# A change to a kernel

A Trainium2 kernel in Tile. Each change is traced through the code before it is run; then its result is given, and at the end why.

## The inputs

From the reference program:

~~~python
D_MODEL = 1024
BATCH = 1
SEQ = 512
DEPTH = 2
N_META = 16
CHUNK = 64
EPS = 1e-6
HG_HEADS = 4
HG_DIM = 128
HG_WIDTH = HG_HEADS * HG_DIM
RET_HEADS = 4
RET_DK = 32
RET_DV = 64
RET_QK_WIDTH = RET_HEADS * RET_DK
RET_V_WIDTH = RET_HEADS * RET_DV
ROPE_BASE = 10000.0
LRU_WIDTH = 256
LRU_BLOCKS = 4
LRU_BLOCK = LRU_WIDTH // LRU_BLOCKS
LRU_CONV = 4
LRU_C = 8.0
D_MIX = HG_WIDTH + RET_V_WIDTH + LRU_WIDTH
IN_SIZES = (HG_WIDTH, HG_WIDTH, HG_WIDTH, HG_WIDTH,
            RET_QK_WIDTH, RET_QK_WIDTH, RET_V_WIDTH, RET_V_WIDTH,
            LRU_WIDTH, LRU_WIDTH)
IN_COLS = sum(IN_SIZES)
IN_SPLITS = tuple(int(s) for s in np.cumsum(IN_SIZES)[:-1])
D_FF = 2816
FFN_CONV = 3
N_MIXERS = 2
N_ATTN_LAYERS = (DEPTH + 1) // 2
N_GMLP_LAYERS = DEPTH // 2
DIFF_HEADS = 8
DIFF_HEAD_DIM = D_MODEL // DIFF_HEADS // 2
DIFF_V_DIM = 2 * DIFF_HEAD_DIM
DIFF_QK_WIDTH = DIFF_HEADS * 2 * DIFF_HEAD_DIM
DIFF_V_WIDTH = DIFF_HEADS * DIFF_V_DIM
Q_BLOCK = 128
GMLP_GROUPS = 8
def setup_inputs(seed=0):
    out = dict(first_inputs(seed))
    for name, value in second_inputs(seed + 1).items():
        if name != "x":
            out[name + "_2"] = value
    return out
def setup_inputs(seed=0):
    import zlib
    import numpy as np
    out = dict(_drawn_inputs(seed))
    spreads = {}
    factors = {'lru_gate_a_b': 6.231, 'lru_gate_i_b': 4.59}
    for name, (base, spread) in spreads.items():
        noise = np.random.default_rng([zlib.crc32(name.encode()), seed]).standard_normal(out[name].shape)
        drawn = base * np.exp(spread * noise) if base else spread * noise
        out[name] = __import__('jax').numpy.asarray(drawn.astype(out[name].dtype))
    for name, factor in factors.items():
        out[name] = (out[name] * factor).astype(out[name].dtype)
    return out
~~~

## The kernel

This version passes the check below. Parts that the changes do not touch are left out, as marked.

~~~python
import math
from contextlib import ExitStack, contextmanager
import numpy as np
import concourse.bass as bass
import concourse.tile as tile
from concourse import mybir
F32 = mybir.dt.float32
F32R = mybir.dt.float32r
AF = mybir.ActivationFunctionType
ALU = mybir.AluOpType
AX = mybir.AxisListType
PSUM = bass.MemoryType.PSUM
P = 128
D = 1024
KD = D // P
# ... lines 16 to 24 left out
PGROUPS = ((0, 2), (2, 4), (4, 7), (7, 11))
# ... lines 26 to 40 left out
W1_ORDER = _w1_order()
AOUT_ORDER = (4, 5, 6, 7, 0, 1, 2, 3)
_COLS = {}
def _layout_cols():
    n = 0
    for name, c in (
        [(f"{a}{l}", KD) for l in range(2) for a in ("norm_mix_g", "norm_ffn_g", "ffn1_norm", "mix_norm", "ffn2_norm")]
        + [("final_norm_g", KD)]
# ... lines 49 to 52 left out
        + [("q_norm", 1), ("k_norm", 1), ("subln", 1), ("lamq1", 1), ("lamk1", 1), ("lamq2", 1), ("lamk2", 1),
           ("gmlp_b_in", 16), ("gmlp_b_out", KD), ("ln_g", 16), ("ln_b", 16)]
# ... lines 55 to 58 left out
NCOLS = _layout_cols()
# ... lines 60 to 63 left out
class WStream:
# ... lines 65 to 72 left out
        self.items, self.parts = [], []
        self.slot_of, self.taken = {}, set()
        self.half_of, self.held = {}, {}
# ... lines 76 to 79 left out
    def item(self, ap, stage=None):
        self.items.append([ap, stage, 0])
        return len(self.items) - 1
    def part(self, key, src, n, a=0, sums=(), wide=False):
        for o, x, y in sums:
            for t in (o, x, y):
                self.items[t][2] += 1
        self.items[src][2] += 2
        self.parts.append((key, src, a, n, sums, wide))
    def add(self, key, ap, stage=None, wide=False):
        n = ap.shape[1]
        t = self.item(ap, stage)
        for a in range(0, n, n if wide else self.HALF):
            self.part(key, t, n if wide else min(n - a, self.HALF), a, (), wide)
# ... lines 94 to 99 left out
    def add_pair(self, key, quad, stage):
        st = {}
        def get(n, i):
            if n not in st:
                st[n] = self.item([quad[j] for j in i] if isinstance(i, tuple) else quad[i], stage)
            return st[n]
        def step(n):
            k = key + (n,)
            if n == 0:
                self.part(k, get("11", 0), 1024, 0, (), True)
            elif n == 1:
                self.part(k, get("s", (1, 2)), 1024, 0, (), True)
            elif n == 2:
                self.part(k, st["11"], 1024, 0, ((st["11"], st["11"], st["s"]),), True)
            elif n == 3:
                self.part(k, get("12", 3), 1024, 0, (), True)
            elif n == 4:
                self.part(k, get("21", (1, 0)), 1024, 0, (), True)
            elif n == 5:
                self.part(k, st["12"], 1024, 0, ((st["12"], st["12"], st["11"]),), True)
            else:
                self.part(k, get("22", 2), 1024, 0, (), True)
# ... lines 122 to 128 left out
    def close_stage(self):
        assert all(s < self.RAW for s in self.taken) and all(h < 2 * self.SPLIT for h in self.held)
        del self.raws[self.RAW:], self.his[self.SPLIT:], self.los[self.SPLIT:]
        self.stage = None
    def _oldest(self, free):
        return min(free, key=lambda x: self.used_at.get(x, -1))
    def _load(self, upto=None):
        while self.n_load < min(len(self.items), upto or len(self.items)):
            ap, stage, _ = self.items[self.n_load]
            own = stage is not None and stage == self.stage
# ... lines 139 to 142 left out
            s = min(extra or free, key=lambda x: self.used_at.get(("r", x), -1))
            self.taken.add(s)
            self.slot_of[self.n_load] = s
            if isinstance(ap, list):
# ... lines 147 to 165 left out
    def _hi(self):
        if self.n_hi >= len(self.parts):
            return False
        key, src, a, n, sums, wide = self.parts[self.n_hi]
        if any(t not in self.slot_of for t in [src] + [t for o in sums for t in o]):
            self._load()
            if any(t not in self.slot_of for t in [src] + [t for o in sums for t in o]):
                return False
        w = 1024 if wide else self.HALF
        own = self.stage is not None and self.items[src][1] == self.stage
# ... lines 176 to 182 left out
        hs = min(free, key=lambda f: max(self.used_at.get(("h", h), -1) for h in f))
# ... lines 184 to 191 left out
        hi = self.his[hs[0] // 2][:, c:c + n]
        self.nc.scalar.activation(out=hi, in_=self._tile(src)[:, a:a + n], func=AF.Copy)
        self._drop(src)
# ... lines 195 to 197 left out
    def _lo(self):
        key, src, a, n, sums, wide = self.parts[self.n_lo]
        hs = self.half_of[self.n_lo]
        c = (hs[0] % 2) * self.HALF
        hi, lo = self.his[hs[0] // 2][:, c:c + n], self.los[hs[0] // 2][:, c:c + n]
        self.nc.vector.tensor_tensor(lo, self._tile(src)[:, a:a + n], hi.bitcast(F32), ALU.subtract)
        self._drop(src)
# ... lines 205 to 214 left out
    def prime(self, n=None):
        self._load(n)
    def prepare(self):
        self._ahead()
    def get(self, key):
        assert self.parts[self.i][0] == key, (key, self.parts[self.i][0])
        while self.i < len(self.parts) and self.parts[self.i][0] == key:
            self._ahead()
            while self.n_lo <= self.i:
                assert self.n_hi > self.n_lo, (key, self.parts[self.n_hi][0], self.taken)
                self._lo()
            i = self.i
            n, hs = self.parts[i][3], self.half_of.pop(i)
            c = (hs[0] % 2) * self.HALF
            self.i += 1
            yield self.his[hs[0] // 2][:, c:c + n], self.los[hs[0] // 2][:, c:c + n], n // P
            for h in hs:
                del self.held[h]
                self.age += 1
                self.used_at["h", h] = self.age
class Model:
    def __init__(self, tc, io):
        assert set(self.MERGE) == set(range(KD))
        self.tc, self.nc, self.io = tc, tc.nc, io
        self.pending_norm = None
        self.later = []
        self.rest = []
        self.n_s = 4
        self.slabwise = False
        self.budget = 0.0
        self.table, self.table_load, self.table_users = None, None, []
    def col(self, name, j=0):
        c, n = _COLS[name]
# ... lines 248 to 261 stand in the diff
            mybir.DependencyInfo(mybir.DependencyClass.NoSync, mybir.DependencyReason.DATA), reason="activation tables")
    def act(self, out, a, f, **k):
        want = TABLES.get(f)
        if want is not None and want != self.table:
            load = self.nc.scalar.preload_act_table_set(want)
            for i in self.table_users:
                self.after(load, i)
            self.table, self.table_load, self.table_users = want, load, []
        i = self.nc.scalar.activation(out=out, in_=a, func=f, **k)
        if want is not None:
            self.after(i, self.table_load)
            self.table_users.append(i)
    def mm(self, out, lhsT, rhs, start=True, stop=True, **k):
# ... lines 275 to 281 stand in the diff
    def unit(self, key, x, new=None, ps=None, first=True, final=True):
        if ps is None:
            ps = new() if new else self.new_g()
        parts = self.parts(ps)
        k, last = 0, self.ws.slabs(key) - 1
        for hi, lo, n in self.ws.get(key):
            for j in range(n):
                wh, wl = hi[:, j * P:(j + 1) * P], lo[:, j * P:(j + 1) * P]
                xh, xl = x(k)
                for ww, xx, a, b in (
                        (wh, xh, first and k == 0, False), (wh, xl, False, False), (wl, xh, False, final and k == last)):
                    for o, c in parts:
                        self.mm(o, ww, xx[:, c], start=a, stop=b)
                k += 1
                if self.slabwise:
                    self.advance(self.budget)
            if self.budget and k <= last and not self.slabwise:
                self.advance(self.budget)
        if self.pending_norm is not None:
            f, self.pending_norm = self.pending_norm, None
            f()
# ... lines 303 to 308 stand in the diff
            return t[:, 0, :] if self.T == T2 else t
        return self.psum.tile([P, 512], F32, tag="g", name="g", bufs=4)
    def new_g2(self):
        return self.new_s(), self.new_s()
    def new_s(self):
        return self.psum.tile([P, 512], F32, tag="s", name="s", bufs=self.n_s)
    def hv(self, k):
        return self.h[k][:, T1 - self.T:T1]
    def parts(self, ps):
        if self.T == T2:
            return [(ps, slice(0, T2))]
        n = self.T // 2
        a, b = ps if isinstance(ps, tuple) else (ps[:, 0, :], ps[:, 1, :])
        return [(a[:, 0:n], slice(0, n)), (b[:, 0:n], slice(n, 2 * n))]
# ... lines 323 to 333 left out
    STEPS = ((0, "a", True), (1, "c", True), (4, "a", False), (2, "b", True), (5, "a", False), (3, "c", False),
# ... lines 335 to 337 left out
    def slot(self, k, s, lo=False):
        n = self.T // 2
        if s < 4:
            t = (self.xlo if lo else self.xhi)[2 * k + s // 2]
            c = s % 2
        else:
            t = self.tx[k][{(4, 0): 0, (5, 0): 0, (4, 1): 2, (5, 1): 2, (6, 0): 1, (6, 1): 1}[s, int(lo)]]
            c = int(lo) if s == 6 else s - 4
        return t[:, c * n:(c + 1) * n]
    def slots(self, k, s, lo=False):
        n = self.T // 2
        t = (self.xlo if lo else self.xhi)[2 * k + s // 2] if s < 4 else self.tx[k][2 * int(lo)]
        return t[:, 0:2 * n]
    def prep_first(self, k, g, ng):
        n = self.T // 2
        a, b = self.hv(k)[:, 0:n], self.hv(k)[:, n:2 * n]
# ... lines 354 to 357 left out
        self.tt(d, a, b, ALU.subtract)
        self.act(self.slot(k, 0), a, AF.Copy, scale=ng)
        self.act(self.slot(k, 1), d, AF.Copy, scale=g)
        self.stt(self.slot(k, 0, True), a, ng, self.slot(k, 0).bitcast(F32), ALU.mult, ALU.subtract)
        self.stt(self.slot(k, 1, True), d, g, self.slot(k, 1).bitcast(F32), ALU.mult, ALU.subtract)
    def prep_second(self, k, g1, g2):
        n = self.T // 2
        h1, h2, t4 = self.hv(k), self.hv(k + 4), self.shared(12, name="t4")[:, 0:n]
        b2, t = (self.np.tile([P, T1], F32, tag=t, name="ops", bufs=1)[:, 0:2 * n] for t in ("nx", "nw"))
        self.act(b2, h2, AF.Copy, scale=g2)
        self.stt(t[:, n:2 * n], h1[:, n:2 * n], g1, b2[:, n:2 * n], ALU.mult, ALU.subtract)
        self.stt(t[:, 0:n], h1[:, 0:n], g1, t[:, n:2 * n], ALU.mult, ALU.subtract)
        self.act(self.slots(k, 4), t, AF.Copy)
        self.tt(t4, b2[:, 0:n], t[:, 0:n], ALU.subtract)
        self.tt(self.slots(k, 4, True), t, self.slots(k, 4).bitcast(F32), ALU.subtract)
        self.act(self.slot(k, 6), t4, AF.Copy)
        self.act(self.slots(k, 2), h2, AF.Copy, scale=g2)
        self.tt(self.slot(k, 6, True), t4, self.slot(k, 6).bitcast(F32), ALU.subtract)
    def prep_third(self, k, g2):
        self.stt(self.slots(k, 2, True), self.hv(k + 4), g2, self.slots(k, 2).bitcast(F32), ALU.mult, ALU.subtract)
    def prep_pair(self, m, gname, late=False):
        g = lambda j: self.col(gname, j)
        rest = []
        if m < 4:
            self.prep_first(m, g(m), self.ncols[:, _COLS[gname][0] + m:_COLS[gname][0] + m + 1])
        else:
            self.prep_second(m - 4, g(m - 4), g(m))
            rest.append(lambda: self.prep_third(m - 4, g(m)))
        rest.append(lambda: self.prep_sq(m))
# ... lines 387 to 391 left out
    def pair_step(self, key, n, ps):
        s, _, start = self.STEPS[n]
        w = self.T // 2
        for wh, wl, _ in self.ws.get(key + (n,)):
            for e in range(2):
                o = ps[:, e, 0:w]
                for k in range(4):
                    c = slice((4 * e + k) * P, (4 * e + k + 1) * P)
                    xh, xl = self.slot(k, s), self.slot(k, s, True)
                    self.mm(o, wh[:, c], xh, start and k == 0, False, skip_group_check=not start)
                    self.mm(o, wh[:, c], xl, False, False, skip_group_check=not start)
                    self.mm(o, wl[:, c], xh, False, k == 3, skip_group_check=not start)
# ... lines 404 to 407 left out
        if n == 4 and self.pending_norm is not None:
            f, self.pending_norm = self.pending_norm, None
            f()
        elif self.later:
            self.later.pop(0)()
    def xg(self, k):
        return self.xhi[k], self.xlo[k]
    def prep(self, k, gname):
        self.prep_x(k, gname)
# ... lines 417 to 423 stand in the diff
        if k == 0:
            self.act(self.ssq[:, 0:T], self.hv(k), AF.Square)
        else:
            self.act(sq[:, 0:T], self.hv(k), AF.Square)
            self.tt(self.ssq[:, 0:T], self.ssq[:, 0:T], sq[:, 0:T], ALU.add)
    def finish_norm(self):
        parts = self.parts(self.new_s() if self.T == T2 else (self.new_s(), self.new_s()))
        self.means(parts, self.ones_d, self.ssq[:, 0:self.T])
        self.rsqrt_parts(self.rstd, parts)
    def means(self, parts, ones, src):
        n = src.shape[1]
        hi, lo = (self.np.tile([P, T1], F32R, tag=t, name="nsplit", bufs=1)[:, 0:n] for t in ("nw", "nx"))
        self.split(src, hi, lo)
        for o, c in parts:
            self.mm(o, ones, hi[:, c], True, False)
            self.mm(o, ones, lo[:, c], False, True)
    def rsqrt_parts(self, out, parts):
        n = max(c.stop for _, c in parts)
        w = self.np.tile([P, T1], F32, tag="nw", name="nw", bufs=1)
        x = self.np.tile([P, T1], F32, tag="nx", name="nx", bufs=1)
        for o, c in parts:
            self.act(x[:, c], o, AF.Identity, scale=-0.5, bias=self.halfeps)
            self.act(out[:, c], o, AF.Ln, bias=self.eps)
        self.act(out[:, 0:n], out[:, 0:n], AF.Exp, scale=-0.5)
        self.act(w[:, 0:n], out[:, 0:n], AF.Square)
        self.tt(w[:, 0:n], w[:, 0:n], x[:, 0:n], ALU.mult)
        self.stt(out[:, 0:n], w[:, 0:n], 1.5, out[:, 0:n], ALU.add, ALU.mult)
    def units(self):
# ... lines 452 to 458 stand in the diff
            self.pair_units((0, l, 0), io["w1_up"][l], io["w1_down"][l])
        for l in range(DEPTH):
            self.pair_units((1, l, 1), io["w2a_up"][l], io["w2a_down"][l])
            if l == 0:
                for g in range(2):
                    for n, kind in enumerate("qkv"):
                        for kp in range(4):
                            ws.add((1, l, kind, g, kp), io["wa_in"][2 * n + g, kp])
                for half, order in enumerate((AOUT_ORDER, range(KD))):
                    for n in range(4):
                        t = ws.item(io["wa_out"][half, n])
                        for i in range(2):
                            ws.part((1, l, "aout", order[2 * n + i], half), t, 512, 512 * i)
            else:
                for n in range(4):
                    for kp in range(4):
                        ws.add((1, l, "gv", n, kp), io["wg_v"][n, kp])
                for half in range(2):
                    for j in range(8):
                        ws.add((1, l, "gu", half * 8 + j), io["wg_u"][half * 8 + j])
                    for m in range(KD):
                        ws.add((1, l, "gout", half, m), io["wg_out"][m, half])
            self.pair_units((1, l, 2), io["w2b_up"][l], io["w2b_down"][l])
    def pair_seq(self):
        seq = []
        for gi, (a, b) in enumerate(PGROUPS):
            for p in range(a, b):
                late = list(range(KD)) if gi and p == a else []
                for n in range(7):
                    seq.append(("step", p, n))
                    if n > 1 and late:
                        seq.append(("down", gi - 1, late.pop(0)))
                seq += [("down", gi - 1, m) for m in late]
        return seq + [("down", len(PGROUPS) - 1, m) for m in range(KD)]
    def pair_units(self, key, up, down):
        step = {}
        for what, n, m in self.pair_seq():
            if what == "step":
                if m == 0:
                    step[n] = self.ws.add_pair(key + ("pair", n), up[n], key)
                step[n](m)
            else:
                a, b = PGROUPS[n]
                self.ws.add(key + ("down", n, m), down[m][:, 2 * a * P:2 * b * P], key, wide=True)
    def run(self):
        tc, nc, io = self.tc, self.nc, self.io
        with ExitStack() as ctx:
            cp = ctx.enter_context(tc.tile_pool(name="const", bufs=1))
            hp = ctx.enter_context(tc.tile_pool(name="h", bufs=1))
            wp = ctx.enter_context(tc.tile_pool(name="w", bufs=1))
            self.np = ctx.enter_context(tc.tile_pool(name="norm", bufs=1))
            self.h = [hp.tile([P, T1], F32, name=f"h{k}") for k in range(KD)]
            self.xhi = [hp.tile([P, T1], F32R, name=f"xhi{k}") for k in range(KD)]
            self.xlo = [hp.tile([P, T1], F32R, name=f"xlo{k}") for k in range(KD)]
# ... lines 513 to 515 left out
            self.cols = cp.tile([P, NCOLS], F32, name="cols")
# ... lines 517 to 520 left out
            self.one_d = cp.tile([P, 1], F32, name="one_d")
            self.ident = cp.tile([P, P], F32, name="ident")
            self.perm = cp.tile([P, P], F32, name="perm")
            self.tri = cp.tile([P, P], F32, name="tri")
            self.neg = cp.tile([P, P], F32, name="neg")
            self.ws = WStream(nc, wp)
            self.units()
            self.T, self.block = T1, 1
# ... lines 529 to 540 stand in the diff
            nc.vector.memset(self.lneps, LNEPS)
            nc.gpsimd.memset(self.one_d, 1.0 / D)
            self.block1()
            self.T, self.block = T2, 2
            self.block2()
    def block1(self):
# ... lines 547 to 553 stand in the diff
            v = self.np.tile([P, T1], F32, tag="nx", name="nx", bufs=1)[:, 0:P]
            if n < 2:
                self.nc.vector.memset(v, 1.0 / (D, P)[n])
            else:
                self.nc.gpsimd.dma_start(v, self.io["sq"][4])
            self.act(t, v, AF.Copy)
        self.pending_norm = self.finish_norm
        for l in range(DEPTH):
            with tc.tile_pool(name="psm1", bufs=1, space=PSUM, reuse_waits="tile") as self.psum:
                self.mixer1(l)
            self.ffn1(l)
    def ffn1(self, l):
# ... lines 566 to 572 left out
        with self.ffn_pools() as fp:
# ... lines 574 to 579 left out
            self.ws.open_stage(key, fp, 4, 2)
            chain = {c: self.psum.tile([P, 2, 512], F32, name="chain" + c) for c in "acb"}
            ahead = {}
            first, second, both = slice(pad, pad + w), slice(pad + w, pad + n_in), slice(pad, pad + n_in)
            r = self.rstd
            def conv(p, f):
                y = []
                for e, kind in enumerate(("gate", "val")):
                    t, j = u[:, e, f, :], e * KF + 2 * p + f
                    y.append(fp.tile([P, T1], F32, tag="y" + kind, name="y", bufs=1 + e)[:, 0:n_out])
                    self.act(y[e], t[:, lead:lead + n_out], AF.Identity, scale=self.col(cw, 2 * 44 + j), bias=self.col(f"ffn_conv_b{l}", j))
                    self.stt(y[e], t[:, lead - 1:lead - 1 + n_out], self.col(cw, 44 + j), y[e], ALU.mult, ALU.add)
                    self.stt(y[e], t[:, lead - 2:lead - 2 + n_out], self.col(cw, j), y[e], ALU.mult, ALU.add)
# ... lines 593 to 596 left out
            for what, n, m in self.pair_seq():
                if what == "step":
# ... lines 599 to 603 left out
                    elif m == 3:
                        self.tt(u[:, :, 0, first], b, ev[0], ALU.subtract)
                    elif m == 4:
                        self.tt(u[:, :, 1, second], a, ev[1], ALU.subtract)
                    elif m == 5:
                        self.tt(u[:, :, 0, second], c, ev[2], ALU.subtract)
                        self.tt(u[:, :, 0, both], u[:, :, 0, both], self.each(r[:, 0:n_in]), ALU.mult)
                        conv(n, 0)
                    else:
                        self.tt(u[:, :, 1, second], u[:, :, 1, second], self.each(r[:, w:n_in]), ALU.mult)
                        self.tt(u[:, :, 1, first], a, self.each(r[:, 0:w]), ALU.mult)
                        conv(n, 1)
                        chain["a"], chain["b"] = chain["b"], chain["a"]
                else:
                    self.T = n_out
                    hm = self.hv(m)
# ... lines 620 to 628 left out
            self.ws.close_stage()
        self.n_s = 4
        self.pending_norm = self.finish_norm if nextg else self.finish_both
    @contextmanager
    def ffn_pools(self):
        with self.tc.tile_pool(name="psf", bufs=1, space=PSUM, reuse_waits="tile") as self.psum, \
                self.tc.tile_pool(name="ffn", bufs=1, reuse_waits="tile") as fp:
# ... lines 636 to 639 left out
    def down_unit(self, key, n, m, ghi, glo):
        for hi, lo, slabs in self.ws.get(key + ("down", n, m)):
            for c in self.token_parts():
                ps = self.new_s()[:, 0:c.stop - c.start]
                self.down_slabs(ps, c, n, hi, lo, 0, slabs, slabs, ghi, glo)
                yield ps, c
    def token_parts(self):
        T = self.T
        return [slice(0, T)] if T == T2 else [slice(0, T // 2), slice(T // 2, T)]
    def down_slabs(self, ps, c, n, hi, lo, a, b, slabs, ghi, glo):
        for k in range(a, b):
            wh, wl = hi[:, k * P:(k + 1) * P], lo[:, k * P:(k + 1) * P]
            xh, xl = (g[(PGROUPS[n][0] + k // 2) % 4][:, k % 2, c] for g in (ghi, glo))
            self.mm(ps, wh, xh, k == 0, False)
            self.mm(ps, wh, xl, False, False)
            self.mm(ps, wl, xh, False, k == slabs - 1)
    def down_ahead(self, key, n, places, ghi, glo):
        units = {}
        for m, place in enumerate(places):
            get = self.ws.get(key + ("down", n, m))
            hi, lo, slabs = next(get)
            parts = []
            for i, c in enumerate(self.token_parts()):
                ps = (self.new_s() if place is None else place[:, i, :])[:, 0:c.stop - c.start]
                self.down_slabs(ps, c, n, hi, lo, 0, slabs - 2, slabs, ghi, glo)
                parts.append((ps, c))
            units[m] = get, hi, lo, slabs, parts
        def rest(get, hi, lo, slabs, parts):
            for ps, c in parts:
                self.down_slabs(ps, c, n, hi, lo, slabs - 2, slabs, slabs, ghi, glo)
                yield ps, c
            assert next(get, None) is None
        return {m: rest(*u) for m, u in units.items()}
    def prep_both(self, m):
        hm, gf = self.hv(m), self.col("final_norm_g", m)
# ... lines 675 to 681 stand in the diff
        if m < 4:
            self.prep_first(m, g(m), self.ngains[:, m:m + 1])
        else:
            self.prep_second(m - 4, g(m - 4), g(m))
            self.prep_third(m - 4, g(m))
        for s, scale in ((self.ssq[:, 0:T2], 1.0), (self.ssq2, gf)):
            if m == 0:
                self.act(s, hm, AF.Square, scale=scale)
            else:
                sq = self.np.tile([P, T1], F32, tag="sq", name="sq", bufs=1)[:, 0:T2]
                self.act(sq, hm, AF.Square, scale=scale)
                self.tt(s, s, sq, ALU.add)
    def finish_both(self):
        r, t = self.rstd[:, 0:T2], self.ssq2
        r1 = self.np.tile([P, T1], F32, tag="sq", name="rstd1", bufs=1)[:, 0:T2]
        ps, ps2 = self.new_s(), self.new_s()
# ... lines 698 to 704 left out
        def stream(k):
            hm = self.hv(k)
            self.later.append(lambda: self.stt(hm, hm, self.col("final_norm_g", k), r1, ALU.mult, ALU.mult))
        for k in range(KD):
# ... lines 709 to 716 left out
    def ffn2(self, l, which, nextg):
# ... lines 718 to 720 left out
        with self.ffn_pools() as fp:
# ... lines 722 to 725 left out
            self.ws.open_stage(key, fp, 4, 2)
            chain = {c: self.psum.tile([P, 2, 512], F32, name="chain" + c) for c in "acb"}
            r = self.rstd[:, 0:T2]
            for what, n, m in self.pair_seq():
                if what == "step":
# ... lines 731 to 735 left out
                    elif m == 3:
                        self.tt(y[:, :, 0, 0:w], b, ev[0], ALU.subtract)
                    elif m == 4:
                        self.tt(y[:, :, 1, w:], a, ev[1], ALU.subtract)
                    elif m == 5:
                        self.tt(y[:, :, 0, w:], c, ev[2], ALU.subtract)
# ... lines 742 to 751 left out
                else:
                    hm = self.hv(m)
                    for ps, _ in self.down_unit(key, n, m, ghi, glo):
                        self.stt(hm, ps, 0.5, hm, ALU.mult, ALU.add)
                    if n == len(PGROUPS) - 1:
                        if nextg is None:
                            nc.sync.dma_start(self.io["out"][m], hm)
# ... lines 759 to 762 left out
            self.ws.close_stage()
        self.n_s = 4
        if nextg:
            self.pending_norm = self.finish_norm
    def start(self, gen, name):
        self.streams.append([gen, next(gen, None), name])
    def step(self, s):
        s[1] = next(s[0], None)
        if s[1] is None:
# ... lines 772 to 774 left out
    def advance(self, budget):
        for s in list(self.streams):
            first = True
            while s[1] is not None and self.ready(s):
                kind, cost = s[1][:2]
                if (kind == "T" and not first) or (budget <= 0 and cost > 0):
                    break
                budget -= cost
                first = False
                self.step(s)
    def until(self, *flag):
        while flag not in self.flags:
            assert self.streams
            self.advance(1000.0)
    def finish_streams(self):
        while self.streams:
# ... lines 791 to 802 stand in the diff
        self.act(e1, e1, AF.Exp)
        self.tt(m, e0, e1, ALU.add)
        self.nc.vector.reciprocal(r, m)
        self.tt(e0, e0, r, ALU.mult)
        self.tt(e1, e1, r, ALU.mult)
        self.tt(e1, e0, e1, ALU.add)
        self.tt(self.lbv, e1, e0, ALU.subtract)
        self.ts(self.lbm, self.lbv, -1.0, ALU.mult, 1.0, ALU.add)
        self.ts(e1, self.lbm, 1e-18, ALU.max)
        self.act(self.lbc1, e1, AF.Ln)
        self.c8, self.nc8 = p.tile([P, 4], F32, name="c8"), p.tile([P, 4], F32, name="nc8")
# ... lines 814 to 820 stand in the diff
        self.nc.vector.reciprocal(s, s)
        self.tt(s, s, e, ALU.mult)
        self.tt(s2, s, s, ALU.mult)
        self.nc.vector.memset(q, 1.0 / 17)
        for n in (15, 13, 11, 9, 7, 5, 3, 1):
            self.tt(q, q, s2, ALU.mult)
            self.ts(q, q, 1.0 / n, ALU.add)
        self.tt(q, q, s, ALU.mult)
        self.ts(lam, lam, -1.0, ALU.mult, 0.0, ALU.max)
        self.stt(self.nc8, q, 2.0, lam, ALU.mult, ALU.add)
        self.ts(self.nc8, self.nc8, 8.0, ALU.mult)
        self.ts(self.c8, self.nc8, -1.0, ALU.mult)
    MERGE = (0, 1, 2, 3, 6, 7, 4, 5)
    def mixer1(self, l):
        tc, nc, io = self.tc, self.nc, self.io
        self.streams = []
        self.flags = set()
        with ExitStack() as ctx:
            self.mx = mx = ctx.enter_context(tc.tile_pool(name="mix", bufs=1, reuse_waits="tile"))
            self.on = {k: mx.tile([P, T1], F32, tag="on", name="on", bufs=KD + 1) for k in self.MERGE}
            self.maskl = mx.tile([P, NMASK], F32, name="maskl")
            self.gw = mx.tile([P, 2, 2, P], F32, name="gw")
            nc.gpsimd.dma_start(self.maskl, io["maskl"])
            nc.gpsimd.memset(self.gw, 0.0)
            for b in range(4):
                r, c = (b % 2) * 64, b // 2
                nc.gpsimd.dma_start(self.gw[r:r + 64, :, c, r:r + 64], io["gatew"][l, b])
            raw = {}
            mhi, mlo, gated = {}, {}, []
            self.budget = 2.5
            n_out = T1 if l + 1 < DEPTH else TC
            late = slice(T1 - n_out, T1)
            for n, (kind, j, _) in enumerate(W1_ORDER):
                gate = kind in ("hg", "ly", "rg")
# ... lines 855 to 861 stand in the diff
                    t = mx.tile([P, T1], F32, tag="h" + kind, name="h" + kind, bufs=2)
                    self.scaled(t, 0, ps)
                    raw[kind] = t
                    if kind == "v":
                        if l == 0 and j == 0:
                            self.lb_setup()
                        self.start(self.hgrn(l, j, raw["f"], raw["q"], raw["v"]), f"head{j}")
                elif kind == "lx":
# ... lines 870 to 872 left out
                    raw[kind, j] = t
                    if j == 1:
                        self.start(self.lru(l, raw["lx", 0], raw["lx", 1]), "lru")
                elif kind in ("rq", "rk", "rv"):
                    t = mx.tile([P, T1], F32, tag=kind, name=kind, bufs=2 if kind == "rv" else 1)
                    self.tt(self.tv(t), self.pv(ps), self.tv(self.rstd), ALU.mult)
                    raw[kind, j] = t
                    if kind == "rv" and j == 1:
                        self.start(self.retention(l, raw["rq", 0], raw["rk", 0], raw["rv", 0], raw["rv", 1]), "ret")
                else:
                    t = mx.tile([P, T1], F32, tag="gate", name="gate", bufs=2)[:, 0:n_out]
                    self.tt(self.tv(t), self.pv(ps), self.tv(self.rstd, late.start), ALU.mult)
                    self.act(t, t, AF.Gelu_apprx_tanh if kind == "ly" else AF.Silu)
                    k = {"hg": 0, "rg": 4, "ly": 6}[kind] + j
                    self.until("on", k)
                    o = self.on[k][:, late]
                    if kind == "ly":
                        self.tt(o, o, t, ALU.mult)
                    else:
                        g = self.col(f"hg_norm_g{l}" if kind == "hg" else f"ret_norm_g{l}")
                        self.stt(o, o, g, t, ALU.mult, ALU.mult)
                    gated.append(k)
# ... lines 895 to 899 left out
            for m in range(KD):
                ps = self.unit((0, l, "out", m), lambda k: (mhi[self.MERGE[k]], mlo[self.MERGE[k]]))
                hm = self.hv(m)
                self.tt(self.tv(hm), self.pv(ps), self.tv(hm), ALU.add)
                self.prep_pair(m, f"norm_ffn_g{l}")
            self.pending_norm = self.finish_norm
    LEFT = ("hq", "hq", "hv", "hv", "K", "K", "Q", "Q")
    def merge(self, ks, mhi, mlo, late):
        for k in ks:
            mhi[k] = self.mx.tile([P, T1], F32R, tag=self.LEFT[len(mhi)], name="mhi", bufs=2)[:, late]
            mlo[k] = self.mx.tile([P, T1], F32R, tag="on", name="mlo", bufs=KD + 1)[:, late]
# ... lines 911 to 917 left out
    def hgrn(self, l, hd, z, q, v):
# ... lines 919 to 928 left out
        self.stt(K, z, 0.0, t, ALU.max, ALU.add)
        self.stt(z, z, 0.0, t, ALU.min, ALU.subtract)
# ... lines 931 to 933 left out
        else:
            self.act(K, K, AF.Exp, scale=-1.0, bias=self.lbc1[:, hd:hd + 1])
            self.ts(z, z, self.lbm[:, hd:hd + 1], ALU.mult, self.lbv[:, hd:hd + 1], ALU.add)
        self.act(q, q, AF.Silu)
        self.stt(Q, q, P ** -0.5, z, ALU.mult, ALU.mult)
# ... lines 939 to 942 left out
        for j, c in enumerate(tok):
            nc.tensor.transpose(ps2[:, c] if j < 4 else ps3[0:16, 0:P], v[:, c], self.ident)
# ... lines 945 to 949 left out
        for c in tok[:4]:
            self.mm(pd[:, c], K[:, c], q[:, c])
# ... lines 952 to 956 left out
        for m in LEVELS:
# ... lines 958 to 964 left out
            if m <= 8:
                for j in range(4):
                    self.mm(chunks(ps[:, 64 * j:64 * j + 64], m), K[:, tok[j]], Qv[:, j * w:(j + 1) * w, 1, :])
                self.mm(chunks(ps[0:16, 256:264], m), K[:, tok[4]], Qv[:, 4 * w:, 1, :])
                if m == 1:
                    self.mm(ps[0:16, 264:280], K[:, tok[4]], q[:, tok[4]])
# ... lines 971 to 974 left out
            else:
                for b in range(w):
                    r = 2 * m * b
                    for j in range(4):
                        c = j * P + r
                        self.mm(ps[r:r + m, j * m:(j + 1) * m], K[:, c:c + m], Q[:, c + m:c + 2 * m])
# ... lines 981 to 997 left out
        ps = self.new_s()
        for c in tok[:4]:
            nc.tensor.transpose(ps[:, c], K[:, c], self.ident)
# ... lines 1001 to 1004 left out
        for c in tok[:4]:
            self.mm(pk[:, c], kT[:, c], vT[:, c])
        st = mx.tile([P, 512], F32, tag="st", name="st", bufs=1)
        self.act(st[:, 0:P], pk[:, 0:P], AF.Copy)
        for j in range(1, 4):
            self.stt(st[:, tok[j]], st[:, tok[j - 1]], G[:, j:j + 1], pk[:, tok[j]], ALU.mult, ALU.add)
        yield "T", 0.1
        po, po2 = self.new_s(), self.new_s()
        for j in range(5):
            c = slice(j * P, min(T1, (j + 1) * P))
            out = po[:, c] if j < 4 else po2[:, 0:16]
            if j < 4:
                self.mm(out, vT[:, c], sc[:, c], True, j == 0)
            else:
                self.mm(out, vT[0:16, 512:640], st16, True, False)
            if j:
                self.mm(out, st[:, (j - 1) * P:j * P], Q[:, c], False, True)
        o = self.on[hd]
        sq, r = tmp("E", 1), tmp("nr", 1)
        self.act(o[:, 0:512], po, AF.Copy)
        self.act(o[:, 512:528], po2[:, 0:16], AF.Copy)
        self.act(sq, o, AF.Square)
        self.flags.add(("o", hd))
        yield "T", 2.0
        parts = self.two_parts()
        self.means(parts, self.ones_h, sq)
# ... lines 1031 to 1033 left out
    def lru(self, l, x0, x1):
# ... lines 1035 to 1038 left out
        for c, x in enumerate((x0, x1)):
# ... lines 1040 to 1042 left out
            self.act(t, x[:, 4:4 + T1], AF.Identity, scale=self.col(cw, 6 + c), bias=self.col(f"lru_conv_b{l}", c))
            for w in range(3):
                self.stt(t, x[:, 1 + w:1 + w + T1], self.col(cw, 2 * w + c), t, ALU.mult, ALU.add)
            y.append(t)
        for c in range(2):
            yield "T", 0.0
            for n, (lst, bias) in enumerate(((r, "gate_a_b"), (g, "gate_i_b"))):
                t = tmp(((8, 4), (2, 1))[n][c])
                for ps, cc in self.two_parts():
                    self.mm(ps, self.gw[:, n, c, :], y[c][:, cc])
                    self.act(t[:, cc], ps, AF.Sigmoid, bias=self.col(f"{bias}{l}", c))
                lst.append(t)
        th = []
        for c in range(2):
            yield "V", 2.0
            t = (x0, x1)[c][:, 4:4 + T1]
            self.act(t, r[c], AF.Tanh, scale=self.nc8[:, 2 * l + c:2 * l + c + 1])
            th.append(t)
        for c in range(2):
# ... lines 1062 to 1066 left out
            self.stt(w, th[c], 1.0, d, ALU.add, ALU.mult)
            self.stt(d, w, -2.0, d, ALU.add, ALU.mult)
# ... lines 1069 to 1076 left out
    def retention(self, l, rq, rk, v0, v1):
        mx, nc = self.mx, self.nc
        def tmp(name, bufs=1, n=T1):
            return mx.tile([P, n], F32, tag=name, name=name, bufs=bufs)
        yield "V", 0.0
        tables = [[tmp(("rope", "hq")[n], 2) for _ in range(2)] for n in range(2)]
        for n in range(2):
            for i in range(2):
                nc.gpsimd.dma_start(tables[n][i], self.io["rope"][n][:, i * T1:(i + 1) * T1])
        for (cos, sin), x in zip(tables, (rq, rk)):
# ... lines 1087 to 1089 left out
            for ps, c in parts:
                self.mm(ps, self.perm, x[:, c])
# ... lines 1092 to 1097 left out
        for n, x in enumerate((v0, v1)):
            yield "I", 0.0
            ps, ps2 = self.new_s(), self.new_s()
            for j in range(4):
                nc.tensor.transpose(ps[:, j * P:(j + 1) * P], x[:, j * P:(j + 1) * P], self.ident)
            nc.tensor.transpose(ps2[0:16, 0:P], x[:, 512:528], self.ident)
# ... lines 1104 to 1106 left out
            vt.append(t)
# ... lines 1108 to 1111 left out
        ps = self.new_s()
        for c in tok[:4]:
            nc.tensor.transpose(ps[:, c], kr[:, c], self.ident)
# ... lines 1115 to 1117 left out
        ps = self.new_s()
        for pair in range(2):
            r = slice(64 * pair, 64 * pair + 64)
            for j, c in enumerate(tok[:4]):
                self.mm(ps[r, c], kT[:, j * P + 64 * pair:j * P + 64 * pair + 64], vt[pair][:, c])
# ... lines 1123 to 1126 left out
        def scores(hh):
# ... lines 1128 to 1130 left out
            for j, c in enumerate(tok):
                self.mm(ps[:, c] if j < 4 else ps2[0:16, 0:16], kr[hr, c], qr[hr, c])
            self.tt(chunks(sT[:, 0:512]), chunks(ps), each(self.tri), ALU.mult)
            self.tt(sT[0:16, 512:528], ps2[0:16, 0:16], self.tri[0:16, 0:16], ALU.mult)
            return sT
        def outputs(pair, sTs):
            o, r = self.on[4 + pair], slice(64 * pair, 64 * pair + 64)
            po, po2 = self.new_s(), self.new_s()
            for j, c in enumerate(tok):
                n = 16 if j == 4 else P
                out = po2[:, 0:16] if j == 4 else po[:, c]
                for e, sT in enumerate(sTs):
                    er = slice(64 * e, 64 * e + 64)
                    self.mm(out[er, :], vt[pair][0:n, j * P + 64 * e:j * P + 64 * e + 64], sT[0:n, c], True, j == 0)
                if j:
                    self.mm(out, st[r, tok[j - 1]], qr[r, c], False, True)
            self.act(o[:, 0:512], po, AF.Copy)
            self.act(o[:, 512:528], po2[:, 0:16], AF.Copy)
        def center(o):
            sq = tmp("rtmp", 2)
            parts = self.two_parts()
            self.means(parts, self.ones_b, o)
            for ps, c in parts:
                self.tt(o[:, c], o[:, c], ps, ALU.subtract)
            self.act(sq, o, AF.Square)
            return sq
        def scale(pair, sq):
            o = self.on[4 + pair]
            parts = self.two_parts()
            self.means(parts, self.ones_b, sq)
# ... lines 1161 to 1170 left out
        sq = center(self.on[4])
        outputs(1, sTs)
        yield "T", 3.8
        scale(0, sq)
        sq = center(self.on[5])
        yield "T", 2.6
        scale(1, sq)
    def tok_chunk(self, keys, new):
        pss = [new() for _ in range(4)]
        k = 0
        for n, key in enumerate(keys):
            for wh, wl, _ in self.ws.get(key):
                for t in range(4):
                    c = slice(t * P, (t + 1) * P)
                    self.mm(pss[t], self.xhi[k][:, c], wh, k == 0, False)
                    self.mm(pss[t], self.xlo[k][:, c], wh, False, False)
                    self.mm(pss[t], self.xhi[k][:, c], wl, False, k == KD - 1)
                k += 1
            if n == 1 and self.pending_norm is not None:
                f, self.pending_norm = self.pending_norm, None
# ... lines 1191 to 1193 left out
        return pss
    def small_rsqrt(self, out, ms, eps, epscol, scale=1.0):
# ... lines 1196 to 1198 left out
        self.ts(x, ms, -0.5 * scale, ALU.mult, -0.5 * eps, ALU.add)
# ... lines 1200 to 1202 left out
        self.stt(out, w, 1.5, out, ALU.add, ALU.mult)
    def attention(self, l):
        tc, nc = self.tc, self.nc
        self.streams, self.flags = [], set()
        with tc.tile_pool(name="attn", bufs=1, reuse_waits="tile") as self.mx:
# ... lines 1208 to 1214 left out
            for g in range(2):
                qk, rq, vt = {}, [], []
                for kind in "qkv":
                    pss = self.tok_chunk([(1, l, kind, g, kp) for kp in range(4)], self.new_g)
                    if g and kind == "q":
                        self.until("tr", 3)
                    for t in range(4):
# ... lines 1222 to 1232 left out
                        sq = mx.tile([P, 512], F32, tag="p1", name="sq", bufs=2)
# ... lines 1234 to 1251 left out
            pss = {}
# ... lines 1253 to 1265 left out
    def attn_setup(self):
        mx = self.mx
        self.lam = mx.tile([P, 1], F32, name="lam")
# ... lines 1269 to 1277 left out
        ps = self.new_s()
# ... lines 1279 to 1282 left out
    def diff_head(self, h, j, qs, ks, rq, vt, ohi, olo):
        mx, nc = self.mx, self.nc
        hc = slice(j * P, (j + 1) * P)
        def tmp(name, bufs=2, n=T2):
# ... lines 1287 to 1289 left out
        for src, dst, g in ((qs, qT, self.gq), (ks, kT, self.col("k_norm"))):
# ... lines 1291 to 1326 left out
        def ov(i, aT, o, so):
# ... lines 1328 to 1332 left out
            sq = tmp("osq", 1, P)
# ... lines 1334 to 1351 left out
        ps = self.new_s()
        for i in range(4):
            nc.tensor.transpose(ps[:, i * P:(i + 1) * P], o[:, i * P:(i + 1) * P], self.ident)
        self.act(ohi, ps, AF.Copy, scale=self.gs)
        self.stt(olo, ps, self.gs, ohi.bitcast(F32), ALU.mult, ALU.subtract)
        self.flags.add(("a", h))
    def gmlp(self, l):
        tc, nc, io = self.tc, self.nc, self.io
        self.streams, self.flags = [], set()
        with tc.tile_pool(name="gmlp", bufs=1, reuse_waits="tile") as self.mx:
# ... lines 1362 to 1385 left out
            for n in range(4):
                pss = self.tok_chunk([(1, l, "gv", n, kp) for kp in range(4)], self.new_g if n % 2 == 0 else self.new_s)
# ... lines 1388 to 1436 left out
    def gcol(self, which, j):
# ... lines 1438 to 1440 left out
        ps = self.new_s()
# ... lines 1442 to 1463 left out
def host_arrays(i):
# ... lines 1465 to 1469 left out
    a["w1_in"] = np.stack([_tiles(i["w_in"][l], order) for l in range(2)])
# ... lines 1471 to 1519 left out
    ident = np.eye(P, dtype=f)
    swap = (p // 32) * 32 + (p % 32 + 16) % 32
    perm = ident[swap]
    tri = (p[:, None] <= p[None, :]).astype(f)
    neg = np.where(p[None, :] <= p[:, None], f(0), f(-1e30)).astype(f)
# ... lines 1525 to 1554 left out
def kernel(**inputs):
# ... lines 1556 to 1560 left out
    io = {n: nc.dram_tensor(n, a.shape, F32, kind="ExternalInput").ap() for n, a in arrays.items()}
    io["out"] = nc.dram_tensor("out", (KD, P, T2), F32, kind="ExternalOutput").ap()
# ... lines 1563 to 1566 left out
~~~

## The check

Each version is built for the chip and then run in the instruction-level simulator with its race detector on. The run must end, and the outputs must be finite and agree with the reference within bounds. A version can fail by a data race, a semaphore race, a deadlock, NaN or inf, wrong values, a read of memory that it has not written, or a refusal by the build. The simulator fills memory that was never written with NaN and refuses most reads of bytes that still belong to an earlier tile. Tile gives a tile its slot at its first write; tiles of one tag take their slots in the order in which the code first writes them, while other ready work may be reordered; a deadlock over slots is found when the kernel is built. The race detector takes semaphore waits and drains, with what follows from them, as order. Queue order serves between TensorE's matmuls and transposes, except in the row-tile case below; on another engine it does not order a compute instruction's write after an earlier compute instruction's read, whatever the distance. It also counts as data races, when nothing orders them, two engines on one PSUM bank and 32-partition quadrant, reads included; two matmuls from different row tiles of one tiling mode into one bank and quadrant; and two Pool instructions in which different Q7 cores both read or both write the same 16 partitions, the cores being counted from each operand's start partition. A wait on an engine's compute instruction covers its earlier compute instructions. Most reads of SBUF or PSUM bytes last written under another tensor's name are refused, padding included.

## Change 1, to the kernel above

~~~diff
--- before.py
+++ after.py
@@ -248,14 +248,14 @@
         assert j < n
         return self.cols[:, c + j:c + j + 1]
     def tt(self, out, a, b, op):
-        self.nc.vector.tensor_tensor(out, a, b, op)
+        return self.nc.vector.tensor_tensor(out, a, b, op)
     def ts(self, out, a, s1, op0, s2=None, op1=None):
         if op1 is None:
-            self.nc.vector.tensor_scalar(out=out, in0=a, scalar1=s1, scalar2=None, op0=op0)
+            return self.nc.vector.tensor_scalar(out=out, in0=a, scalar1=s1, scalar2=None, op0=op0)
         else:
-            self.nc.vector.tensor_scalar(out=out, in0=a, scalar1=s1, scalar2=s2, op0=op0, op1=op1)
+            return self.nc.vector.tensor_scalar(out=out, in0=a, scalar1=s1, scalar2=s2, op0=op0, op1=op1)
     def stt(self, out, a, s, b, op0, op1):
-        self.nc.vector.scalar_tensor_tensor(out=out, in0=a, scalar=s, in1=b, op0=op0, op1=op1)
+        return self.nc.vector.scalar_tensor_tensor(out=out, in0=a, scalar=s, in1=b, op0=op0, op1=op1)
     def after(self, later, earlier):
         self.tc.add_manual_dep(
             later.ins, earlier.ins.name,
@@ -275,7 +275,7 @@
         self.nc.tensor.matmul(out, lhsT, rhs, start=start, stop=stop, **k)
     def split_scaled(self, src, gcol, hi, lo):
         self.act(hi, src, AF.Copy, scale=gcol)
-        self.stt(lo, src, gcol, hi.bitcast(F32), ALU.mult, ALU.subtract)
+        return self.stt(lo, src, gcol, hi.bitcast(F32), ALU.mult, ALU.subtract)
     def split(self, src, hi, lo):
         self.act(hi, src, AF.Copy)
         self.tt(lo, src, hi.bitcast(F32), ALU.subtract)
@@ -303,6 +303,24 @@
         elif self.later:
             self.later.pop(0)()
         return ps
+    def two_units(self):
+        pss = [self.new_g2() for _ in range(2)]
+        for half in range(2):
+            gets = [self.ws.get((0, "first", u, half)) for u in range(2)]
+            ws = [next(g) for g in gets]
+            for j in range(4):
+                k = 4 * half + j
+                xh, xl = self.xg(k)
+                for (hi, lo, _), ps in zip(ws, pss):
+                    wh, wl = hi[:, j * P:(j + 1) * P], lo[:, j * P:(j + 1) * P]
+                    for ww, xx, a, b in ((wh, xh, k == 0, False), (wh, xl, False, False), (wl, xh, False, k == KD - 1)):
+                        for o, c in self.parts(ps):
+                            self.mm(o, ww, xx[:, c], start=a, stop=b)
+            for g in gets:
+                assert next(g, None) is None
+        f, self.pending_norm = self.pending_norm, None
+        f()
+        return pss
     def new_g(self):
         if self.block == 1:
             t = self.psum.tile([P, 2, 512], F32, tag="g", name="g", bufs=2)
@@ -417,7 +435,7 @@
         self.prep_sq(k)
     def prep_x(self, k, gname):
         T = self.T
-        self.split_scaled(self.hv(k), self.col(gname, k), self.xhi[k][:, 0:T], self.xlo[k][:, 0:T])
+        return self.split_scaled(self.hv(k), self.col(gname, k), self.xhi[k][:, 0:T], self.xlo[k][:, 0:T])
     def prep_sq(self, k):
         T = self.T
         sq = self.np.tile([P, T1], F32, tag="sq", name="sq", bufs=1)
@@ -452,7 +470,13 @@
         io = self.io
         ws = self.ws
         for l in range(DEPTH):
-            for n, (kind, j, m) in enumerate(W1_ORDER):
+            first = 0 if l else 2
+            if first:
+                ts = [ws.item(io["w1_in"][l, n]) for n in range(2)]
+                for half in range(2):
+                    for n in range(2):
+                        ws.part((0, "first", n, half), ts[n], 512, 512 * half)
+            for n, (kind, j, m) in list(enumerate(W1_ORDER))[first:]:
                 ws.add((0, l, kind, j), io["w1_in"][l, n])
             for m in range(KD):
                 ws.add((0, l, "out", m), io["w1_out"][l, m])
@@ -529,12 +553,13 @@
             nc.gpsimd.dma_start(self.cols[:, 0:KD], io["cols"][:, 0:KD])
             for k in range(KD):
                 nc.sync.dma_start(self.h[k], io["xT"][k])
-                if k == 0:
-                    self.ws.prime(1)
+                if k in (0, 2):
+                    self.ws.prime(1 + k // 2)
+            self.ws.prime(3)
+            nc.sync.dma_start(self.cols[:, KD:], io["cols"][:, KD:])
+            for n, t in enumerate((self.ident, self.perm, self.tri, self.neg)):
+                nc.sync.dma_start(t, io["sq"][n])
             self.ws.prime()
-            nc.gpsimd.dma_start(self.cols[:, KD:], io["cols"][:, KD:])
-            for n, t in enumerate((self.ident, self.perm, self.tri, self.neg)):
-                nc.gpsimd.dma_start(t, io["sq"][n])
             self.ncols = cp.tile([P, 11 * KD], F32, name="ncols")
             nc.vector.memset(self.eps, EPS)
             nc.vector.memset(self.halfeps, -0.5 * EPS)
@@ -547,7 +572,7 @@
         tc = self.tc
         self.ws.prepare()
         for k in range(KD):
-            self.prep_x(k, "norm_mix_g0")
+            self.last_x = self.prep_x(k, "norm_mix_g0")
         for k in range(KD):
             self.prep_sq(k)
         for n, t in enumerate((self.ones_d, self.ones_h, self.ones_b)):
@@ -675,7 +700,7 @@
         if m == 0:
             c0, c1 = _COLS["final_norm_g"][0], _COLS["ffn1_norm0"][0]
             self.gains, self.ngains = (t[:, c1:c1 + KD] for t in (self.cols, self.ncols))
-            self.tt(self.gains, self.cols[:, c0:c0 + KD], self.cols[:, c1:c1 + KD], ALU.mult)
+            self.after(self.tt(self.gains, self.cols[:, c0:c0 + KD], self.cols[:, c1:c1 + KD], ALU.mult), self.last_x)
             self.ts(self.ngains, self.gains, -1.0, ALU.mult)
             self.ssq2 = self.rstd[:, 0:T2]
         g = lambda j: self.gains[:, j:j + 1]
@@ -791,12 +816,12 @@
             self.advance(1000.0)
     def lb_setup(self):
         p = self.persist
-        self.ts(self.ncols, self.cols[:, 0:11 * KD], -1.0, ALU.mult)
+        early = [self.ts(self.ncols, self.cols[:, 0:11 * KD], -1.0, ALU.mult)]
         m, e0, e1, r = (p.tile([P, 4], F32, name=f"lbt{i}") for i in range(4))
         self.lbv, self.lbm, self.lbc1 = (p.tile([P, 4], F32, name=f"lbc{i}") for i in range(3))
         c0, c1 = _COLS["lb0"][0], _COLS["lb1"][0]
         x0, x1 = self.cols[:, c0:c0 + 4], self.cols[:, c1:c1 + 4]
-        self.tt(m, x0, x1, ALU.max)
+        early.append(self.tt(m, x0, x1, ALU.max))
         self.tt(e0, x0, m, ALU.subtract)
         self.tt(e1, x1, m, ALU.subtract)
         self.act(e0, e0, AF.Exp)
@@ -814,7 +839,9 @@
         lam, e, s, s2, q = (p.tile([P, 4], F32, name=f"lrt{i}") for i in range(5))
         for l in range(2):
             c = _COLS[f"lru_lambda{l}"][0]
-            self.nc.vector.tensor_copy(lam[:, 2 * l:2 * l + 2], self.cols[:, c:c + 2])
+            early.append(self.nc.vector.tensor_copy(lam[:, 2 * l:2 * l + 2], self.cols[:, c:c + 2]))
+        for i in early:
+            self.after(i, self.last_x)
         self.act(e, lam, AF.Abs)
         self.act(e, e, AF.Exp, scale=-1.0)
         self.ts(s, e, 2.0, ALU.add)
@@ -855,7 +882,9 @@
                 if gate:
                     self.T = n_out
                 x = (lambda k: (self.xhi[k][:, late], self.xlo[k][:, late])) if gate else self.xg
-                ps = self.unit((0, l, kind, j), x, self.new_g2 if n < (1 if l else 2) else None)
+                if l == 0 and n == 0:
+                    first = self.two_units()
+                ps = first[n] if l == 0 and n < 2 else self.unit((0, l, kind, j), x, self.new_g2 if n == 0 else None)
                 if kind in "fqv":
                     if kind == "f" and j >= 2:
                         self.until("v1", j - 2)
~~~

### Trace

1. The diff, hunk by hunk.
 - `tt`, `ts`, `stt`, `split_scaled`, `prep_x` now return their instruction. No operand changes.
 - `two_units` is new. It takes two `new_g2` pairs (tag "s", four tiles), reads parts `(0, "first", u, half)`, runs the matmuls of two units interleaved over k, then calls `pending_norm`.
 - `units`: for l = 0 the first two W1 items become items 0 and 1, with four parts of 512 columns in half-major order.
 - `run`: loads are primed in steps; the remaining `cols`, `ident`, `perm`, `tri`, `neg` move from the gpsimd queue to sync.
 - `block1`: `self.last_x` holds the last `prep_x` subtraction.
 - `prep_both`, `lb_setup`: NoSync edges from some VectorE instructions to `last_x`.
 - `mixer1`: for l = 0, n = 0 and 1 use `first`; `new_g2` for n == 0 otherwise.

2. PSUM slots in `two_units`. `new_g2` gives two "s" tiles of [P, 512] fp32, one bank each. `self.n_s` is 4 in `__init__`, so two pairs fill exactly four slots. Tag "g" in block 1 has two [P, 2, 512] tiles, two banks each: 4 banks. The total is 8, which is all of PSUM.
 Are more "s" tiles asked for before these are released? `f()` is `finish_norm`, called in `two_units` before `pss` is returned. With T = T1 = 528 (slices run to 528), `finish_norm` does `self.parts((self.new_s(), self.new_s()))` whenever T is not T2. Those are the fifth and sixth "s" tiles.

3. Does that wait form a cycle? The first four "s" tiles hold the sums of units 0 and 1. Their readers come in `mixer1` after `two_units` returns: for kind "f", "q" or "v", `self.scaled(t, 0, ps)`, and for the others a multiplication by `self.rstd`. `self.rstd` is written by `rsqrt_parts` in `finish_norm`, from tiles five and six. The body of `scaled` is not printed, but `pending_norm` exists because the units are computed with the unnormalised x and need rstd at evacuation, as the printed branch `self.tt(self.tv(t), self.pv(ps), self.tv(self.rstd), ALU.mult)` shows.
 So slot five would need a release of unit 0's tile, whose reader needs rstd, which needs slot five. The question is whether slot count or tile use avoids it.

4. The old code as a test of that reading. For l = 0 the old line was `self.new_g2 if n < (1 if l else 2) else None`, so units 0 and 1 both took "s" pairs with l = 0. In `unit`, the `pending_norm` call runs at the end of unit 0, when only two "s" tiles were taken; `finish_norm` then took the third and fourth. Unit 1 took the fifth and sixth, which waited for the releases of unit 0's pair, an order that ends because rstd was already computable. So the old order was pair, norm, pair with four slots. The new order is pair, pair, norm with four slots.

5. Could `n_s` be larger here? It is set to 4 in `__init__` and again after the ffn stages by `self.n_s = 4`. No printed line of `run` or `block1` before `mixer1(0)` changes it, and lines 529 to 572 of the diff's neighbourhood show none. A value of 6 would need 6 + 4 = 10 banks while the "g" tiles live in the same pool `psm1`; the Trainium skill's PSUM page gives 8 banks of 2 KiB per partition. Four is therefore the most that fits beside two double-bank "g" tiles.

6. Does `new_g2` possibly route elsewhere? Its printed body is `return self.new_s(), self.new_s()`, both with tag "s" and `bufs=self.n_s`. `parts` takes the tuple as `a, b = ps`, writing `a[:, 0:264]` and `b[:, 0:264]`, so all four tiles are written at k = 0. Their slots are taken then, in code order, and kept until their last readers.

7. Is the reader of the four tiles really behind rstd? W1_ORDER's first entries are unseen. The branches by kind: "f"/"q"/"v" go through `self.scaled(t, 0, ps)`; "lx" sits in left-out lines; "rq/rk/rv" and the gates multiply by rstd in print. A PSUM evacuation without rstd would leave `scaled` nothing to scale by, since it takes only the destination, an offset and `ps`. Even if some evacuation were free of rstd, its instruction is written after `finish_norm` in the code, and tile five's first write comes earlier. The scheduler may reorder ready work, so only a reader that depends on rstd closes the cycle. `scaled`'s body is left out; its name and the sibling branch support that it does.

8. The weight stream. Item 0 gives parts (u0, h0), item 1 (u1, h0), then h1 of each. `get` asserts the key equals `parts[i]`; `ws = [next(g) for g in gets]` starts generator 0, which advances `i` to 1, then generator 1 to 2. The closing `next(g, None)` finds a different key at `parts[2]` and ends, releasing held halves. Slabs of 512 columns give j 0 to 3, and k = 4·half + j. The accumulation start is at k == 0 and the stop at k == 7, in separate banks, so no zero region is shared.

9. The moved DMAs. `cols[:, KD:]`, `ident`, `perm`, `tri` and `neg` are still written by one DMA each, under the same names, before their readers in program order; Tile adds the waits. `prime(1)` at k = 0, `prime(2)` at k = 2, `prime(3)` and `prime()` fit `_load(upto)`, which counts items. These are all plain HWDGE copies without cast.

10. The NoSync edges. `last_x` is a VectorE instruction of `block1`, traced before `lb_setup` and `prep_both`; all the later ones are VectorE too. An edge from an earlier to a later instruction of one queue adds no cycle unless the earlier one, or work that it depends on, waits for a slot that only the later one, or work behind it, frees; `last_x` writes `xlo7`, a tile with a slot of its own, and so are `xhi7` and `h7`, which it reads. `ts` with `early = [...]` now gets a real instruction.

11. Weighing. Steps 8 to 10 close. Steps 2 to 7 leave a cycle over the four "s" slots: units 0 and 1 hold all four, `finish_norm` needs a fifth to form rstd, and the evacuation that would free a slot needs rstd. It does not depend on timing, so the forecast is that the build finds a deadlock over slots. The one reservation is the unprinted body of `scaled`.

Verdict before the run: it deadlocks (chance of passing: 6 in 100).

### Result

The version deadlocked.

~~~text
DeadlockException: Deadlock detected!
Tile s_323 (needed by I-329, InstMatmult from kernel.py::275) is waiting for a slot of tag 's' (without tag= or offset=, a tile's tag is its name) of pool 'psm1' (bufs=4); all of that tag's slots are held by s_218, s_219, s_220, s_221.
Tile g_585 (needed by I-589, InstMatmult from kernel.py::275) is waiting for a slot of tag 'g' (without tag= or offset=, a tile's tag is its name) of pool 'psm1' (bufs=2); all of that tag's slots are held by g_350, g_481.
If the tiles on a line above must be live at the same time, raise bufs= for their tag or give some of them another tag.
  line 1592, in kernel: with _tile.TileContext(nc) as tc:
~~~

## Trying a fix

Steps 2, 3 and 11 found it: `s_218` to `s_221` are the two `new_g2` pairs, and `s_323`, at the `mm` of line 275, is the norm's tile. `g_585` likely waits behind the same missing rstd. The second unit must leave two "s" slots free.

~~~diff
--- before.py
+++ after.py
@@ -305,5 +305,5 @@
         return ps
     def two_units(self):
-        pss = [self.new_g2() for _ in range(2)]
+        pss = [self.new_g2(), self.new_g()]
         for half in range(2):
             gets = [self.ws.get((0, "first", u, half)) for u in range(2)]
~~~

Unit 0 takes two "s" slots and `finish_norm` the other two, so rstd no longer waits for an evacuation. Unit 1 takes one of two "g" tiles, and `parts` accepts that shape, as for the later units. Unit 2 takes the other, and unit 3 waits for an evacuation that can run. PSUM stays at 8 banks. What remains is a second fault in the weight stream or the moved loads, whose left-out lines cannot be counted. Chance of passing: 87 in 100.

The patched version passed the check.

The run confirms that the slot wait is gone and that the patched version passes; it was not run on a chip. The interleaving of the two units stays, and `finish_norm` finds two "s" slots free, so the patch cures the fault rather than quieting the check. It gives up one "g" slot of run-ahead: unit 3 now waits for an evacuation, while the change left both "g" tiles to units 2 and 3. No hunk was tested alone.

## Why change 1 failed

The rule, that a tile waits for a free slot of its tag, comes from the message. The held tiles must therefore not all wait, for their release, on a tile that still needs one of their slots. Before the change `unit` kept to it: it ran `pending_norm` at the end of unit 0, with two of the four "s" slots still free.

On a chip. The build stops while the instructions are being ordered, so no program exists and nothing reaches a chip.

The trace in hindsight. The forecast was right, and steps 2 and 3 decided it. The recount agrees: 2 pairs of 2 tiles plus 2 is 6 against bufs=4, and "g" (2 tiles of 2 banks) plus "s" (4 banks) is 8 banks.

Step 4's "waited for the releases of unit 0's pair" does not hold if unit 0's readers need rstd, as the trace has it: the last reads of the norm's two tiles, the `AF.Ln` activations in `rsqrt_parts`, come before rstd is finished, so the norm's slots come free first and unit 1 could take those. Step 3's "for the others" also takes in "lx", whose lines are left out. Step 7 leaned on the left-out body of `scaled` and on the unseen `W1_ORDER`; the message settles that doubt as far as the cycle goes. Steps 8 to 10 found nothing in the weight stream, the moved loads or the edges, and the patched version passes with those hunks as they were.

To carry over. When a change holds more tiles of one tag at once, count them together with the tiles of that tag that must hold slots before any of them can be released, here those of the deferred `finish_norm`, against that tag's bufs.
